# A change to a kernel

A Trainium2 kernel in Tile for eight cores. Each change is traced through the code before it is run; then its result is given, and at the end why.

## The inputs

From the reference program:

~~~python
D_MODEL = 1024
BATCH = 1
SEQ = 1024
DEPTH = 2
N_A_LAYERS = DEPTH // 2
N_B_LAYERS = DEPTH - N_A_LAYERS
HEAD_DIM = 64
MIX_WIDTH = D_MODEL
MEM_HEADS = 4
MEM_WIDTH = MEM_HEADS * HEAD_DIM
N_MEM = 256
LRU_WIDTH = MIX_WIDTH - MEM_WIDTH
LRU_BLOCKS = 6
LRU_BLOCK = LRU_WIDTH // LRU_BLOCKS
CONV_WIDTH = 4
LRU_C = 8.0
SWA_Q_HEADS = (MIX_WIDTH - MEM_WIDTH) // HEAD_DIM
SWA_KV_HEADS = 4
SWA_GROUP = SWA_Q_HEADS // SWA_KV_HEADS
KV_WIDTH = SWA_KV_HEADS * HEAD_DIM
WINDOW = 128
BLOCK = 128
ROPE_DIM = HEAD_DIM // 4
ROPE_THETA = 500000.0
D_FF = -(-8 * D_MODEL // (3 * 256)) * 256
A_IN_WIDTH = 2 * LRU_WIDTH + MEM_WIDTH
B_IN_WIDTH = SWA_Q_HEADS * HEAD_DIM + MEM_WIDTH
EPS = 1e-6
NEG_INF = -1e30
kernel_name = "hybrid_rglru_swa_sink_yoco"
_drawn_inputs = setup_float32
def setup_float32(seed: int = 0) -> dict:
    key = jax.random.key(0)
    ks = jax.random.split(key, 24)
    def nrm(k, shape, scale):
        return jax.random.normal(k, shape, dtype=jnp.float32) * scale
    def gain(k, shape):
        return 1.0 + 0.05 * jax.random.normal(k, shape, dtype=jnp.float32)
    u = jax.random.uniform(ks[14], (N_A_LAYERS, LRU_WIDTH), dtype=jnp.float32,
                           minval=0.81, maxval=0.998)
    a0 = jnp.sqrt(u)
    lru_lambda = jnp.log(a0) - jnp.log1p(-a0)
    return {
        "x": nrm(ks[0], (BATCH, SEQ, D_MODEL), 1.0),
        "mem": nrm(ks[1], (BATCH, N_MEM, D_MODEL), 1.0),
        "norm_mix_pre": gain(ks[2], (DEPTH, D_MODEL)),
        "norm_mix_post": gain(ks[3], (DEPTH, D_MODEL)),
        "norm_ffn_pre": gain(ks[4], (DEPTH, D_MODEL)),
        "norm_ffn_post": gain(ks[5], (DEPTH, D_MODEL)),
        "mem_norm": gain(ks[6], (D_MODEL,)),
        "w_mem_kv": nrm(ks[7], (DEPTH, D_MODEL, 2 * MEM_WIDTH), D_MODEL ** -0.5),
        "w_in_a": nrm(ks[8], (N_A_LAYERS, D_MODEL, A_IN_WIDTH), D_MODEL ** -0.5),
        "conv_w": nrm(ks[9], (N_A_LAYERS, CONV_WIDTH, LRU_WIDTH), CONV_WIDTH ** -0.5),
        "conv_b": nrm(ks[10], (N_A_LAYERS, LRU_WIDTH), 0.02),
        "w_gate_r": nrm(ks[11], (N_A_LAYERS, LRU_BLOCKS, LRU_BLOCK, LRU_BLOCK), LRU_BLOCK ** -0.5),
        "b_gate_r": nrm(ks[12], (N_A_LAYERS, LRU_WIDTH), 0.02),
        "w_gate_i": nrm(ks[13], (N_A_LAYERS, LRU_BLOCKS, LRU_BLOCK, LRU_BLOCK), LRU_BLOCK ** -0.5),
        "b_gate_i": nrm(ks[15], (N_A_LAYERS, LRU_WIDTH), 0.02),
        "lru_lambda": lru_lambda,
        "norm_kv": gain(ks[16], (D_MODEL,)),
        "w_kv_shared": nrm(ks[17], (D_MODEL, 2 * KV_WIDTH), D_MODEL ** -0.5),
        "w_in_b": nrm(ks[18], (N_B_LAYERS, D_MODEL, B_IN_WIDTH), D_MODEL ** -0.5),
        "sinks": nrm(ks[19], (N_B_LAYERS, SWA_Q_HEADS), 1.0),
        "w_out": nrm(ks[20], (DEPTH, MIX_WIDTH, D_MODEL), MIX_WIDTH ** -0.5),
        "w_ffn_in": nrm(ks[21], (DEPTH, D_MODEL, 2 * D_FF), D_MODEL ** -0.5),
        "w_ffn_out": nrm(ks[22], (DEPTH, D_FF, D_MODEL), D_FF ** -0.5),
    }
def setup_float32(seed=0):
    import zlib
    import numpy as np
    out = dict(_drawn_inputs(seed))
    spreads = {}
    factors = {'mem_norm': 2.816, 'b_gate_r': 8.0, 'b_gate_i': 7.689, 'sinks': 18.023, 'norm_kv': 7.444}
    for name, (base, spread) in spreads.items():
        noise = np.random.default_rng([zlib.crc32(name.encode()), seed]).standard_normal(out[name].shape)
        drawn = base * np.exp(spread * noise) if base else spread * noise
        out[name] = __import__('jax').numpy.asarray(drawn.astype(out[name].dtype))
    for name, factor in factors.items():
        out[name] = (out[name] * factor).astype(out[name].dtype)
    return out
def setup_inputs():
    return {k: jnp.asarray(v).astype(jnp.bfloat16) for k, v in setup_float32(0).items()}
~~~

## The kernel

This version passes the check below.

~~~python
from contextlib import ExitStack
import numpy as np
import ml_dtypes
from concourse import bass, mybir
from concourse.libnrt import PhysicalAddress
from concourse.replica_groups import get_dma_mask_from_physical, logical_to_physical_core_id
BF = mybir.dt.bfloat16
F32 = mybir.dt.float32
ALU = mybir.AluOpType
ACTF = mybir.ActivationFunctionType
AX = mybir.AxisListType
POOL = mybir.EngineType.Pool
G8 = [list(range(8))]
EPS = 1e-6
D = 1024
FF = 2816
FH = FF // 2
GROUPS = [(0, 4), (4, 4), (8, 3)]
def input_shard_spec():
    return {}
def _consts():
    bf = ml_dtypes.bfloat16
    ident = np.eye(128, dtype=np.float32).astype(bf)
    per = np.zeros((8, 128, 80), np.float32)
    for r in range(8):
        p, h = r // 2, r % 2
        for b in range(3):
            for s in range(8):
                on = 1.0 if (s % 2 == h and s < 2 * p) else 0.0
                i = b * 8 + s
                if s == 0:
                    per[r, :, i] = 0.0
                    per[r, :, 24 + i] = 0.0
                else:
                    per[r, :, i] = on
                    per[r, :, 24 + i] = 1.0 - on
                per[r, :, 48 + i] = on
        per[r, :, 72] = 0.5 if p == 0 else 0.0
        per[r, :, 73] = 1.0 if p > 0 else 0.0
        per[r, :, 74] = 1.0 - h
        per[r, :, 75] = float(h)
    q = np.arange(128)[:, None]
    c = np.arange(256)[None, :]
    rel = q + 128 - c
    ok = (rel >= 0) & (rel < 128)
    mask = np.zeros((8, 128, 256), np.float32)
    for r in range(8):
        o = ok & ((r > 0) | (c >= 128))
        mask[r] = np.where(o, 0.0, -1e30)
    inv = 1.0 / (500000.0 ** (np.arange(0, 16, 2, dtype=np.float32) / np.float32(16)))
    ang = np.arange(1024, dtype=np.float32)[:, None] * inv[None, :].astype(np.float32)
    cs, sn = np.cos(ang), np.sin(ang)
    rope = np.concatenate([cs, cs, sn, sn], axis=1).astype(np.float32)
    return ident, per, mask.astype(bf), rope
def kernel(tc, ins, outs):
    nc = tc.nc
    ident_np, per_np, mask_np, rope_np = _consts()
    c_ident = nc.inline_tensor(ident_np, name="c_ident")
    c_per = nc.inline_tensor(per_np, name="c_per")
    c_mask = nc.inline_tensor(mask_np, name="c_mask")
    c_rope = nc.inline_tensor(rope_np, name="c_rope")
    pid = nc.sync.partition_id()
    hh = pid % 2
    pp = pid // 2
    es = ExitStack()
    const = es.enter_context(tc.sbuf_pool(name="const", bufs=1))
    wts = es.enter_context(tc.sbuf_pool(name="wts", bufs=1))
    ffw = es.enter_context(tc.sbuf_pool(name="ffw", bufs=1))
    act = es.enter_context(tc.sbuf_pool(name="act", bufs=1))
    rcv = es.enter_context(tc.sbuf_pool(name="rcv", bufs=1))
    psA = es.enter_context(tc.psum_pool(name="psA", bufs=8))
    def bankA(name="bA"):
        return psA.tile([128, 512], F32, name=name, tag="bA")
    def bankAh(name="bAh"):
        return psA.tile([128, 1024], BF, name=name, tag="bA")
    def mm(out, l, r, start, stop, **k):
        return nc.tensor.matmul(out, lhsT=l, rhs=r, start=start, stop=stop, **k)
    SYNC = mybir.DependencyInfo(mybir.DependencyClass.Sync, mybir.DependencyReason.DATA)
    def behind(i, j):
        tc.add_manual_dep(i.ins, j.ins.name, SYNC, reason="pace loads")
    recent = []
    def ld(out, in_, pace=0, after=None):
        i = nc.sync.dma_start(out=out, in_=in_)
        if pace and len(recent) >= pace:
            behind(i, recent[-pace])
        if after is not None:
            behind(i, after)
        recent.append(i)
        return i
    carry_g = rcv.tile([128, 8, 6], F32, name="carry_g")
    rmix = rcv.tile([128, 2, D], BF, name="rmix")
    rhn = [rcv.tile([128, 8, 128], BF, name=f"rhn{l}") for l in range(2)]
    rff = [rcv.tile([128, D], BF, name=f"rff{l}") for l in range(2)]
    rkv = rcv.tile([128, 768], BF, name="rkv")
    rout = rcv.tile([128, 8, D], BF, name="rout")
    rdum = rcv.tile([128, 24], BF, name="rdum")
    mes = ExitStack()
    ma = mes.enter_context(tc.sbuf_pool(name="mixa", bufs=1))
    warm = const.tile([128, 1], F32, name="warm")
    nc.vector.memset(warm[:], 0.0)
    nc.scalar.preload_act_table_set("natural_log_exp_and_others")
    wz = const.tile([128, 512], BF, name="wz")
    nc.vector.memset(wz[:], 0.0)
    x2 = ma.tile([128, 2, D], BF, name="x2", tag="x2")
    xh = act.tile([128, D], BF, name="xh", tag="ho")
    xs = ins["x"][0]
    for t in range(2):
        ld(x2[:, t, :], xs[bass.ds(pp * 256 + t * 128, 128), :])
    ld(xh[0:3, :], xs[bass.ds((pp * 256 + 1021) % 1024, 3), :])
    sc = nc.scalar.dma_start
    ident = const.tile([128, 128], BF, name="ident")
    sc(out=ident[:], in_=c_ident[:, :])
    vA = const.tile([16, 128], BF, name="vA")
    vB = const.tile([56, 128], BF, name="vB")
    vC = const.tile([24, 128], BF, name="vC")
    sc(out=vA[:], in_=ins["norm_mix_pre"].rearrange("l (k p) -> (l k) p", p=128))
    sc(out=vB[0:24, :], in_=ins["conv_w"][0].rearrange("j (b p) -> (j b) p", p=128))
    gq = nc.gpsimd.dma_start
    for i, n in enumerate(["conv_b", "b_gate_r", "b_gate_i", "lru_lambda"]):
        gq(out=vB[24 + 6 * i:30 + 6 * i, :], in_=ins[n][0].rearrange("(b p) -> b p", p=128))
    gq(out=vB[48:56, :], in_=ins["mem_norm"].rearrange("(k p) -> k p", p=128))
    gq(out=vC[0:16, :], in_=ins["norm_ffn_pre"].rearrange("l (k p) -> (l k) p", p=128))
    gq(out=vC[16:24, :], in_=ins["norm_kv"].rearrange("(k p) -> k p", p=128))
    wA = wts.tile([128, 8, 1024], BF, name="wA0", tag="wA")
    wina = ins["w_in_a"][0].rearrange("(k p) c -> p k c", p=128)
    for kh in range(2):
        ld(wA[:, kh * 4:kh * 4 + 4, 0:384], wina[:, kh * 4:kh * 4 + 4, bass.ds(hh * 384, 384)])
    per = const.tile([128, 80], F32, name="per")
    ld(per[:], c_per[bass.ds(pid, 1), :, :].rearrange("o p c -> p (o c)"))
    wg = wts.tile([128, 2, 3, 128], BF, name="wg")
    ld(wg[:, 0], ins["w_gate_r"][0][bass.ds(hh * 3, 3)].rearrange("b i j -> i b j"))
    ld(wg[:, 1], ins["w_gate_i"][0][bass.ds(hh * 3, 3)].rearrange("b i j -> i b j"))
    mem = [act.tile([128, D], BF, name=f"mem{t}", tag="xn", bufs=2) for t in range(2)]
    for t in range(2):
        ld(mem[t][:], ins["mem"][0][t * 128:(t + 1) * 128, :])
    ld(wA[:, :, 384:768], wina[:, :, bass.ds(768 + hh * 384, 384)])
    wmkv = ins["w_mem_kv"]
    wmk0 = wts.tile([128, 8, 2, 128], BF, name="wmk0")
    ld(wmk0[:, :, 0, :], wmkv[0].rearrange("(k p) c -> p k c", p=128)[:, :, bass.ds(hh * 128, 128)])
    ld(wA[:, :, 768:896], wina[:, :, bass.ds(1536 + hh * 128, 128)])
    ld(wmk0[:, :, 1, :], wmkv[0].rearrange("(k p) c -> p k c", p=128)[:, :, bass.ds(256 + hh * 128, 128)])
    wO = wts.tile([128, 8, D], BF, name="wO0", tag="wO")
    ld(wO[:, 0:3, :], ins["w_out"][0][bass.ds(hh * 384, 384), :].rearrange("(k p) c -> p k c", p=128))
    ld(wO[:, 3, :], ins["w_out"][0][bass.ds(768 + hh * 128, 128), :])
    xo = act.tile([128, D], BF, name="xo")
    ld(xo[:], xs[bass.ds(pid * 128, 128), :])
    wM = wts.tile([128, 8, 512], BF, name="wM0", tag="wM")
    ld(wM[:], wmkv[1].rearrange("(k p) c -> p k c", p=128))
    gpost = [None] * 4
    def load_gpost(i, after=None):
        g = const.tile([128, D], BF, name=f"gpost{i}", tag="gpost", bufs=2)
        ld(g[:], ins["norm_mix_post" if i % 2 == 0 else "norm_ffn_post"][i // 2:i // 2 + 1, :].broadcast_to([128, D]),
           pace=2, after=after)
        gpost[i] = g
    def load_win(l, after={}):
        win = ffw.tile([128, 8, 2, FH], BF, name=f"win{l}", tag="win")
        src = ins["w_ffn_in"][l].rearrange("(k p) c -> p k c", p=128)
        i = 0
        for (t0, n) in GROUPS:
            for g in range(2):
                for kh in range(4):
                    ld(win[:, kh * 2:kh * 2 + 2, g, t0 * 128:(t0 + n) * 128],
                       src[:, kh * 2:kh * 2 + 2, bass.ds(g * FF + hh * FH + t0 * 128, n * 128)], pace=3,
                       after=after.get(i))
                    i += 1
        return win
    def load_wout(l, after=None):
        wout = ffw.tile([128, 11, D], BF, name=f"wou{l}", tag="wou")
        srco = ins["w_ffn_out"][l][bass.ds(hh * FH, FH), :].rearrange("(k p) c -> p k c", p=128)
        for a in range(0, 11, 2):
            b = min(a + 2, 11)
            ld(wout[:, a:b, :], srco[:, a:b, :], pace=2, after=after)
        return wout
    identf = const.tile([128, 128], F32, name="identf")
    onesf = const.tile([128, 128], F32, name="onesf")
    nc.gpsimd.memset(onesf[:], 1.0)
    mhalf = const.tile([128, 1], F32, name="mhalf")
    nc.gpsimd.memset(mhalf[:], -0.5)
    nc.gpsimd.tensor_copy(identf[:], ident[:])
    zz = const.tile([128, 256], F32, name="zz")
    nc.gpsimd.memset(zz[:], 0.0)
    diag = const.tile([128, 12, 128], BF, name="diag")
    def columns(v, n, name):
        ps = bankAh()
        nc.tensor.transpose(ps[:, 0:n], v[:], ident[0:n, 0:n])
        o = const.tile([128, n], F32, name=name)
        nc.vector.tensor_copy(o[:], ps[:, 0:n])
        return o
    uid = [0]
    last_junk = [None]
    def sq_sum(src, n=128):
        uid[0] += 1
        ss = act.tile([128, 4], F32, name=f"ss{uid[0]}", tag="ss", bufs=4)
        junk = act.tile([128, D], BF, name=f"jk{uid[0]}", tag="jk", bufs=1)
        o = 0
        for i, s in enumerate(src):
            w = s.shape[-1]
            nc.scalar.activation(junk[0:n, o:o + w], s, ACTF.Square, accum_out=ss[0:n, i:i + 1])
            o += w
        last_junk[0] = junk
        return ss
    def rstd_of(src, n=128):
        ss = sq_sum(src, n)
        r = act.tile([128, 1], F32, name=f"rs{uid[0]}", tag="rs", bufs=8)
        c = ss[0:n, 0:1]
        if len(src) == 3:
            nc.gpsimd.tensor_scalar(c, c, ss[0:n, 1:2], None, op0=ALU.add)
        if len(src) == 1:
            nc.gpsimd.tensor_scalar(c, c, float(D * EPS), None, op0=ALU.add)
        else:
            m = len(src) - 1
            nc.gpsimd.tensor_scalar(c, c, ss[0:n, m:m + 1], float(D * EPS), op0=ALU.add, op1=ALU.add)
        nc.gpsimd.tensor_tensor(r[0:n], ss[0:n, 0:1], mhalf[0:n], op=ALU.pow)
        return r
    def transposed(xn, n=128):
        o = []
        for a, b in ((0, 5), (5, 8)):
            ps = bankAh()
            for k in range(a, b):
                nc.tensor.transpose(ps[:, (k - a) * n:(k - a + 1) * n], xn[0:n, k * 128:(k + 1) * 128], ident[0:n, 0:n])
            o.append(ps[:, 0:(b - a) * n].rearrange("p (k t) -> p k t", k=b - a))
        return o
    def gain_evac(out, ps, g):
        nc.vector.tensor_tensor(out, ps, g.unsqueeze(2).broadcast_to(list(ps.shape)), op=ALU.mult)
    def gain_evac2(out, ps, g, both=False):
        gain_evac(out[:, 0:5, :], ps[0], g[:, 0:5])
        if both:
            gain_evac(out[:, 5:8, :], ps[1], g[:, 5:8])
            return
        for k in range(5, 8):
            nc.scalar.activation(out[:, k, :], ps[1][:, k - 5, :], ACTF.Copy, scale=g[:, k:k + 1])
    def keep_warm(src, n):
        ps = bankA()
        for i in range(n):
            mm(ps[:, 0:src.shape[-1]], wz[:, 0:128], src, True, True)
    HALF = [slice(0, 512), slice(512, 1024)]
    PART = [slice(0, 640), slice(640, 1024)]
    TRI = [slice(0, 512), slice(512, 768), slice(768, 1024)]
    def post(l, halves, base, outs_, parts=HALF):
        r = rstd_of([halves(i) for i in range(len(parts))])
        gm = act.tile([128, D], F32, name=f"gm{l}", tag="pt", bufs=1)
        for i, s in enumerate(parts):
            nc.vector.scalar_tensor_tensor(gm[:, s], halves(i), 32.0, gpost[l][:, s], op0=ALU.mult, op1=ALU.mult)
        def write(o, which=(0, 1)):
            for s in [PART[i] for i in which]:
                nc.vector.scalar_tensor_tensor(o[:, s], gm[:, s], r[:], base[:, s], op0=ALU.mult, op1=ALU.add)
        for o in outs_:
            write(o)
        return write
    def normed2(h):
        r = rstd_of([h[:, s] for s in PART])
        keep_warm(last_junk[0][:, 512:1024], 6)
        uid[0] += 1
        r32 = act.tile([128, 1], F32, name=f"rr{uid[0]}", tag="rs", bufs=8)
        xn = act.tile([128, D], BF, name=f"xn{uid[0]}", tag="xn", bufs=2)
        nc.vector.tensor_scalar(xn[:, 0:640], h[:, 0:640], r[:], 32.0, op0=ALU.mult, op1=ALU.mult)
        nc.gpsimd.tensor_scalar(r32[:], r[:], 32.0, None, op0=ALU.mult)
        nc.scalar.activation(xn[:, 640:1024], h[:, 640:1024], ACTF.Copy, scale=r32[:])
        return xn
    with tc.collective(
        replica_groups=G8,
        shared_outs=[carry_g[:], rmix[:], rhn[0][:], rhn[1][:], rff[0][:], rff[1][:], rkv[:], rout[:], rdum[:]],
        sems=8,
    ) as cc:
        S_CAR, S_MIX, S_HN0, S_HN1, S_FF0, S_FF1, S_KV, S_OUT = cc.sems
        def share_engines(base, target, node, want):
            ph = [logical_to_physical_core_id(base + r, node, trn_type="TRN2") for r in range(8)]
            masks = [get_dma_mask_from_physical(ph[r], ph[target]) for r in range(8)]
            load = [0] * 16
            res = {}
            for r in sorted(range(8), key=lambda r: (bin(masks[r]).count("1"), r)):
                es_ = sorted((e for e in range(16) if masks[r] >> e & 1), key=lambda e: (load[e], e))[:want]
                for e in es_:
                    load[e] += 1
                res[r] = es_
            return res
        def p2p(sem, fn, n=256, eng=16, gather=False):
            for arm in tc.SwitchCoreId([POOL], n=n):
                lg = arm.logical
                rank = lg % 8
                ps = arm.pa.phys
                used = 0
                todo = fn(rank)
                transfers = []
                for (target, src, dst, *want_) in todo:
                    pd = logical_to_physical_core_id(lg - rank + target, arm.node_id_4 & 1, trn_type="TRN2")
                    free = get_dma_mask_from_physical(ps, pd) & ~used
                    want = want_[0] if want_ else eng // len(todo)
                    es_ = [e for e in range(16) if free >> e & 1][:want]
                    if gather:
                        es_ = share_engines(lg - rank, target, arm.node_id_4 & 1, want)[rank]
                    m = sum(1 << e for e in es_)
                    used |= m
                    pa = PhysicalAddress.from_phys(pd)
                    transfers.append(bass.RemoteDMATransfer(
                        dma_engine_mask=m, srcs=[src],
                        dsts=[bass.Dst(dst, rid=pa.rid, pnc=pa.pnc, write_sem=sem.sem)],
                        alu_op=bass.HOSTGEN_ALU_COPY))
                if transfers:
                    cc.remote_dma_fused(transfers)
        def mem_scores(pool, q_of, k_of, nm_):
            ps = [bankA() for b in range(2)]
            for c in range(2):
                for b in range(2):
                    mm(ps[b][:, c * 256:(c + 1) * 256], q_of(b, c), k_of(b, c), True, True)
            return ps
        def mem_soft(pool, ps, nm_, pr):
            nm = pool.tile([128, 4], F32, name=nm_ + "nm")
            for b in range(2):
                nc.vector.tensor_reduce(nm[:, 2 * b:2 * b + 2], ps[b][:].rearrange("p (u m) -> p u m", u=2), axis=AX.X,
                                        op=ALU.max, negate=True)
            sm = pool.tile([128, 4], F32, name=nm_ + "sm")
            for u in range(4):
                nc.scalar.activation(pr[:, u, :], ps[u // 2][:, (u % 2) * 256:(u % 2 + 1) * 256], ACTF.Exp,
                                     bias=nm[:, u:u + 1], accum_out=sm[:, u:u + 1])
            return pr, sm
        def mem_scale(pr, sm):
            nc.vector.reciprocal(sm[:], sm[:])
            for u in range(4):
                nc.vector.tensor_scalar(pr[:, u, :], pr[:, u, :], sm[:, u:u + 1], None, op0=ALU.mult)
        def mem_out(pr, pT, v_of, out_of):
            pt = bankAh()
            for u in range(4):
                for m in range(2):
                    i = u * 2 + m
                    nc.tensor.transpose(pt[:, i * 128:(i + 1) * 128], pr[:, u, m * 128:(m + 1) * 128], ident[:])
            nc.vector.tensor_copy(pT.rearrange("p a b -> p (a b)"), pt[:])
            po = bankA()
            for c in range(2):
                for b in range(2):
                    for m in range(2):
                        mm(po[b * 64:(b + 1) * 64, c * 128:(c + 1) * 128], v_of(b, c, m), pT[:, (b * 2 + c) * 2 + m, :],
                           m == 0, m == 1)
            nc.scalar.copy(out_of, po[:, 0:256])
        def rows_diag(rs, widths, name):
            out = []
            for i, (r, w) in enumerate(zip(rs, widths)):
                dg = ma.tile([128, 128], F32, name=f"{name}d{i}", tag="dg", bufs=3)
                nc.vector.tensor_scalar(dg[0:w, 0:w], identf[0:w, 0:w], r[0:w], 32.0, op0=ALU.mult, op1=ALU.mult)
                out.append(dg)
            return out
        def rows(dgs, widths):
            ps = bankA()
            o = 0
            for dg, w in zip(dgs, widths):
                mm(ps[:, o:o + w], onesf[0:w, :], dg[0:w, 0:w], True, True)
                o += w
            return ps
        man = tc.manual_schedule(engines={mybir.EngineType.PE, mybir.EngineType.DVE, mybir.EngineType.Activation, POOL})
        man.__enter__()
        pack = ffw.tile([128, 11, D], BF, name="pack", tag="wou")[:].rearrange("p a b -> p (a b)")
        hn = pack[:, 0:2080].rearrange("p (k t) -> p k t", k=8)
        xr = ma.tile([128, 3, 260], BF, name="xr")
        xc = ma.tile([128, 3, 256], BF, name="xc")
        memT = pack[:, 2080:4128].rearrange("p (k t) -> p k t", k=8)
        R0 = ma.tile([128, 260], F32, name="R0")
        keep_warm(wz[:], 9)
        rx = [None] * 3
        xt = []
        ssh = act.tile([128, 1], F32, name="ssh")
        jh = act.tile([128, D], F32, name="jh", tag="f")
        rx[0] = act.tile([128, 1], F32, name="rsh")
        nc.vector.scalar_tensor_tensor(jh[0:3, :], xh[0:3, :], 1.0, xh[0:3, :], op0=ALU.mult, op1=ALU.mult, accum_out=ssh[0:3, :])
        for t in range(2):
            rx[1 + t] = rstd_of([x2[:, t, :]])
            xt.append(transposed(x2[:, t, :]))
            if t == 0:
                vecA = columns(vA, 16, "vecA")
                g_mix = [vecA[:, 0:8], vecA[:, 8:16]]
                gain_evac2(hn[:, :, 3:131], xt[0], g_mix[0], both=True)
        nc.gpsimd.tensor_scalar(ssh[0:3, :], ssh[0:3, :], float(D * EPS), None, op0=ALU.add)
        nc.gpsimd.tensor_tensor(rx[0][0:3], ssh[0:3, :], mhalf[0:3], op=ALU.pow)
        hps = bankAh()
        for k in range(8):
            nc.tensor.transpose(hps[:, k * 4:k * 4 + 3], xh[0:3, k * 128:(k + 1) * 128], ident[0:3, 0:3])
        gain_evac2(hn[:, :, 131:259], xt[1], g_mix[0])
        gain_evac(hn[:, :, 0:3], hps[:, 0:32].rearrange("p (k t) -> p k t", k=8)[:, :, 0:3], g_mix[0])
        keep_warm(wz[:], 4)
        vec = columns(vB, 56, "vecB")
        g_mem = vec[:, 48:56]
        v8 = vec[:, 0:48].rearrange("p (g b) -> p g b", g=8)
        sel = const.tile([128, 8, 3], F32, name="sel")
        nc.vector.tensor_scalar(sel[:], v8[:, :, 0:3], per[:, 74:75], None, op0=ALU.mult)
        nc.vector.scalar_tensor_tensor(sel[:], v8[:, :, 3:6], per[:, 75:76], sel[:], op0=ALU.mult, op1=ALU.add)
        cb, b_r, b_i, lam = (sel[:, 4 + i, :] for i in range(4))
        xr_ps = []
        def proj_xr(b):
            ps = bankA()
            for k in range(8):
                mm(ps[:, 0:259], wA[:, k, b * 128:(b + 1) * 128], hn[:, k, 0:259], k == 0, k == 7)
            xr_ps.append(ps)
        def scale_xr(b):
            nc.vector.tensor_tensor(xr[:, b, 0:259], xr_ps[b][:, 0:259], R0[:, 0:259], op=ALU.mult)
        dgx = rows_diag(rx, (3, 128, 128), "R0")
        for b in range(3):
            for j in range(4):
                i = j * 3 + b
                e = nc.gpsimd if (b, j) in ((1, 2), (1, 3), (2, 0), (2, 1), (2, 2), (2, 3)) else nc.vector
                e.tensor_scalar(diag[:, i, :], ident[:], sel[:, j, b:b + 1], None, op0=ALU.mult)
        rm = [None] * 2
        mt = [None] * 2
        proj_xr(0)
        psR = rows(dgx, (3, 128, 128))
        proj_xr(1)
        rm[0] = rstd_of([mem[0][:]])
        l1 = const.tile([128, 3], F32, name="l1")
        nc.scalar.activation(l1[:], lam, ACTF.Abs)
        nc.scalar.activation(l1[:], l1[:], ACTF.Exp, scale=-1.0)
        nc.scalar.activation(l1[:], l1[:], ACTF.Ln, bias=1.0)
        nc.scalar.activation(R0[:, 0:3], psR[:, 0:3], ACTF.Copy, scale=per[:, 73:74])
        nc.scalar.copy(R0[:, 3:259], psR[:, 3:259])
        rm[1] = rstd_of([mem[1][:]])
        nc.gpsimd.memset(rout[:], 0.0)
        nc.scalar.activation(warm[:], warm[:], ACTF.Tanh)
        ls4 = const.tile([128, 3], F32, name="ls4")
        hb = const.tile([128, 6], F32, name="hb")
        nc.vector.tensor_scalar(hb[:].rearrange("p (g b) -> p g b", g=2), sel[:, 5:7, :], 0.5, None, op0=ALU.mult)
        def f32tile(tag, name, **k):
            return act.tile([128, D], F32, name=name, tag=tag, **k)[:, 0:768].rearrange("p (b t) -> p b t", b=3)
        tr = ma.tile([128, 3, 256], BF, name="tr")
        ti = ma.tile([128, 3, 256], BF, name="ti")
        av = f32tile("h", "av", bufs=2)
        uu = f32tile("h", "uu", bufs=2)
        mu = f32tile("pt", "mu")
        hl = f32tile("f", "hl")
        srs = ma.tile([128, 3], F32, name="srs")
        csend = ma.tile([128, 6], F32, name="csend")
        def conv(b):
            ps2 = bankA()
            for j in range(4):
                mm(ps2[:, 0:256], diag[:, j * 3 + b, :], xr[:, b, j:j + 256], j == 0, j == 3)
            nc.vector.tensor_scalar(xc[:, b, :], ps2[:, 0:256], cb[:, b:b + 1], None, op0=ALU.add)
        def gates(b):
            ps = bankA()
            for gi in range(2):
                mm(ps[:, gi * 256:gi * 256 + 256], wg[:, gi, b, :], xc[:, b, :], True, True)
            nc.scalar.activation(tr[:, b, :], ps[:, 0:256], ACTF.Tanh, bias=hb[:, b:b + 1], scale=0.5,
                                 accum_out=srs[:, b:b + 1])
            nc.scalar.activation(av[:, b, :], tr[:, b, :], ACTF.Exp, bias=ls4[:, b:b + 1], scale=ls4[:, b:b + 1])
            nc.scalar.activation(ti[:, b, :], ps[:, 256:512], ACTF.Tanh, bias=hb[:, 3 + b:4 + b], scale=0.5)
        def gate_fin(b):
            m = mu[:, b, :]
            nc.vector.scalar_tensor_tensor(m, av[:, b, :], -1.0, av[:, b, :], op0=ALU.mult, op1=ALU.mult)
            nc.vector.tensor_scalar(m, m, -1.0, 1.0, op0=ALU.max, op1=ALU.add)
            nc.vector.scalar_tensor_tensor(uu[:, b, :], ti[:, b, :], 1.0, xc[:, b, :], op0=ALU.add, op1=ALU.mult)
        nc.vector.tensor_scalar(ls4[:], lam, 0.0, None, op0=ALU.min)
        nc.vector.tensor_tensor(ls4[:], ls4[:], l1[:], op=ALU.subtract)
        nc.vector.tensor_scalar(ls4[:], ls4[:], 4.0, None, op0=ALU.mult)
        gps = []
        gts = []
        gg = ma.tile([128, 3, 256], BF, name="gg")
        yT = ma.tile([128, 4, 256], BF, name="yT")
        def gate_proj(b):
            ps = bankA()
            for k in range(8):
                mm(ps[:, 0:256], wA[:, k, 384 + b * 128:512 + b * 128], hn[:, k, 3:259], k == 0, k == 7)
            gps.append(ps)
        def gate_in(b):
            gt = ma.tile([128, 256], F32, name="gt", tag="gt", bufs=3)
            nc.vector.tensor_tensor(gt[:], gps[b][:, 0:256], R0[:, 3:259], op=ALU.mult)
            gts.append(gt)
        def mem_up(t):
            gain_evac(memT[:, 0:5, t * 128:(t + 1) * 128], mt[t][0], g_mem[:, 0:5])
            gain_evac(memT[:, 5:8, t * 128:(t + 1) * 128], mt[t][1], g_mem[:, 5:8])
        scale_xr(0)
        conv(0)
        scale_xr(1)
        proj_xr(2)
        gates(0)
        conv(1)
        scale_xr(2)
        gate_proj(0)
        gates(1)
        conv(2)
        gate_proj(1)
        gates(2)
        gate_proj(2)
        mt[0] = transposed(mem[0][:])
        psq = bankA()
        for k in range(8):
            mm(psq[:, 0:256], wA[:, k, 768:896], hn[:, k, 3:259], k == 0, k == 7)
        mt[1] = transposed(mem[1][:])
        keep_warm(wz[:], 7)
        gate_fin(0)
        gate_fin(1)
        dgm = rows_diag(rm, (128, 128), "Rm")
        sg = ma.tile([128, 3], F32, name="sg")
        nc.vector.scalar_tensor_tensor(sg[:], srs[:], 256.0, ls4[:], op0=ALU.add, op1=ALU.mult)
        nc.scalar.activation(csend[:, 0:3], sg[:], ACTF.Exp)
        gate_fin(2)
        for b in range(3):
            nc.scalar.activation(mu[:, b, :], mu[:, b, :], ACTF.Sqrt, scale=0.25)
        for b in range(3):
            gate_in(b)
        def mult_u(b, e):
            nc.vector.tensor_tensor(mu[:, b, 0:1], mu[:, b, 0:1], per[:, 72:73], op=ALU.max)
            e.tensor_tensor(uu[:, b, :], uu[:, b, :], mu[:, b, :], op=ALU.mult)
        def scan0(b):
            nc.vector.tensor_tensor_scan(hl[:, b, :], av[:, b, :], uu[:, b, :], 0.0, op0=ALU.mult, op1=ALU.add)
        mult_u(0, nc.vector)
        mult_u(1, nc.gpsimd)
        scan0(0)
        mult_u(2, nc.vector)
        scan0(1)
        scan0(2)
        cl = nc.vector.tensor_copy(csend[:, 3:6].unsqueeze(2), hl[:, :, 255:256])
        inc = cc.remote_dma_broadcast_einops(carry_g[:], csend[:], remote_sem=S_CAR, repeat="R p f -> S p R f")
        for b in range(3):
            nc.scalar.activation(gg[:, b, :], gts[b][:], ACTF.Gelu_apprx_tanh)
        nc.scalar.preload_act_table_set("exp_and_others")
        mem_up(0)
        mem_up(1)
        psRm = rows(dgm, (128, 128))
        Rm = act.tile([128, 260], F32, name="Rm")
        nc.vector.tensor_copy(Rm[:, 0:256], psRm[:, 0:256])
        mkT0 = ma.tile([128, 256], F32, name="mkT0")
        mv0 = ma.tile([128, 2, 128], BF, name="mv0")
        mqT = ma.tile([128, 256], F32, name="mqT")
        nc.vector.scalar_tensor_tensor(mqT[:], psq[:, 0:256], 0.125, R0[:, 3:259], op0=ALU.mult, op1=ALU.mult)
        psk = bankA()
        for k in range(8):
            mm(psk[:, 0:256], wmk0[:, k, 0, :], memT[:, k, :], k == 0, k == 7)
        nc.vector.tensor_tensor(mkT0[:], psk[:, 0:256], Rm[:, 0:256], op=ALU.mult)
        psc = mem_scores(ma, lambda b, c: mqT[b * 64:(b + 1) * 64, c * 128:(c + 1) * 128],
                         lambda b, c: mkT0[b * 64:(b + 1) * 64, :], "m0")
        psv0 = bankA()
        for t in range(2):
            for k in range(8):
                mm(psv0[:, t * 128:t * 128 + 128], memT[:, k, t * 128:(t + 1) * 128], wmk0[:, k, 1, :],
                   k == 0, k == 7)
        keep_warm(wz[:], 6)
        pr, sm = mem_soft(ma, psc, "m0", pack[:, 4128:5152].rearrange("p (u m) -> p u m", u=4))
        for t in range(2):
            nc.vector.tensor_scalar(mv0[:, t, :], psv0[:, t * 128:t * 128 + 128], rm[t][:], 32.0,
                                    op0=ALU.mult, op1=ALU.mult)
        cc.wait_inc(S_CAR, inc, acquire=[carry_g[:]])
        ca = ma.tile([128, 3, 8], F32, name="ca")
        cbt = ma.tile([128, 3, 8], F32, name="cbt")
        v3 = lambda o: per[:, o:o + 24].rearrange("p (b s) -> p b s", b=3)
        nc.vector.tensor_tensor(ca[:], carry_g[:, :, 0:3].rearrange("p s b -> p b s"), v3(0), op=ALU.mult)
        nc.vector.tensor_tensor(cbt[:], carry_g[:, :, 3:6].rearrange("p s b -> p b s"), v3(48), op=ALU.mult)
        nc.vector.tensor_tensor(ca[:], ca[:], v3(24), op=ALU.add)
        cs = ma.tile([128, 3, 8], F32, name="cs")
        nc.vector.tensor_tensor_scan(cs[:].rearrange("p b s -> p (b s)"), ca[:].rearrange("p b s -> p (b s)"),
                                     cbt[:].rearrange("p b s -> p (b s)"), 0.0, op0=ALU.mult, op1=ALU.add)
        def scan1(b, e):
            nc.vector.tensor_tensor_scan(hl[:, b, :], av[:, b, :], uu[:, b, :], cs[:, b, 7:8], op0=ALU.mult, op1=ALU.add)
            e.tensor_tensor(yT[:, b, :], hl[:, b, :], gg[:, b, :], op=ALU.mult)
        scan1(0, nc.gpsimd)
        nc.vector.reciprocal(sm[:], sm[:])
        for u in range(4):
            nc.scalar.activation(pr[:, u, :], pr[:, u, :], ACTF.Copy, scale=sm[:, u:u + 1])
        scan1(1, nc.gpsimd)
        scan1(2, nc.vector)
        keep_warm(wz[:], 3)
        mem_out(pr, pack[:, 5152:6176].rearrange("p (u m) -> p u m", u=8), lambda b, c, m: mv0[:, m, b * 64:(b + 1) * 64], yT[:, 3, :])
        part = ma.tile([128, 2, D], BF, name="part", tag="x2")
        cps = []
        psw = [[bankA() for n in range(2)] for t in range(2)]
        for t in range(2):
            for n in range(2):
                for k in range(4):
                    mm(psw[t][n][:], yT[:, k, t * 128:(t + 1) * 128], wO[:, k, n * 512:(n + 1) * 512], k == 0, k == 3)
                cps.append((nc.vector.tensor_copy if n == 0 else nc.scalar.copy)(part[:, t, HALF[n]], psw[t][n][:]))
        p2p(S_MIX, lambda r: [(r - r % 2 + t, part[:, t, :], rmix[:, r % 2, :]) for t in range(2)], n=128)
        load_gpost(0, after=cl)
        win0 = load_win(0, after={12: cps[-2]})
        mkT1 = act.tile([128, 2, 256], BF, name="mkT1")
        mv1 = act.tile([128, 2, 256], BF, name="mv1")
        psk = bankA()
        for j in range(2):
            for k in range(8):
                mm(psk[:, j * 256:(j + 1) * 256], wM[:, k, j * 128:(j + 1) * 128], memT[:, k, :], k == 0, k == 7)
        psv = bankA()
        for t in range(2):
            for k in range(8):
                mm(psv[:, t * 256:(t + 1) * 256], memT[:, k, t * 128:(t + 1) * 128], wM[:, k, 256:512],
                   k == 0, k == 7)
        vec = columns(vC, 24, "vecC")
        g_ffn = [vec[:, 0:8], vec[:, 8:16]]
        g_kv = vec[:, 16:24]
        r32m = act.tile([128, 2], F32, name="r32m")
        for t in range(2):
            nc.gpsimd.tensor_scalar(r32m[:, t:t + 1], rm[t][:], 32.0, None, op0=ALU.mult)
        Rm_, psk_, psv_ = Rm, psk, psv
        def mem1_up():
            nc.vector.tensor_tensor(mkT1[:], psk_[:].rearrange("p (j t) -> p j t", j=2),
                                    Rm_[:, 0:256].unsqueeze(1).broadcast_to([128, 2, 256]), op=ALU.mult)
            for t in range(2):
                nc.scalar.activation(mv1[:, t, :], psv_[:, t * 256:(t + 1) * 256], ACTF.Copy, scale=r32m[:, t:t + 1])
        cc.wait_inc(S_MIX, 16, acquire=[rmix[:]])
        mes.close()
        keep_warm(wz[:], 14)
        mixed = act.tile([128, D], F32, name="mixed", tag="f")
        for s in PART:
            nc.vector.tensor_tensor(mixed[:, s], rmix[:, 0, s], rmix[:, 1, s], op=ALU.add)
        h1 = act.tile([128, D], F32, name="h1", tag="h", bufs=2)
        post(0, lambda i: mixed[:, PART[i]], xo, [h1], parts=PART)
        def ffn(l, h_in, win, S_HN, S_FF, fp, later):
            xn = normed2(h_in)
            hT = fp.tile([128, 8, 128], BF, name=f"hT{l}")
            gain_evac2(hT, transposed(xn), g_ffn[l])
            p2p(S_HN, lambda r: [(r ^ 1, hT[:], rhn[l][:])], n=128)
            if l == 0:
                mem1_up()
            mids = []
            wout = None
            for who, src in enumerate((hT, rhn[l])):
                if who == 1:
                    cc.wait_inc(S_HN, 16, acquire=[rhn[l][:]])
                mid = fp.tile([128, 11, 128], BF, name=f"mid{l}{who}")
                for (t0, n) in GROUPS:
                    pg = bankA()
                    pu = bankA()
                    for i in range(n):
                        f = (t0 + i) * 128
                        for g, ps in enumerate((pg, pu)):
                            for k in range(8):
                                m_ = mm(ps[:, i * 128:(i + 1) * 128], win[:, k, g, f:f + 128], src[:, k, :],
                                        k == 0, k == 7)
                                if wout is None:
                                    wout = later(m_)
                    sl = fp.tile([128, 512], BF, name="sl", tag="sl", bufs=2)
                    nc.scalar.activation(sl[:, 0:n * 128], pg[:, 0:n * 128], ACTF.Silu)
                    nc.vector.tensor_tensor(mid[:, t0:t0 + n, :].rearrange("p a b -> p (a b)"), sl[:, 0:n * 128],
                                            pu[:, 0:n * 128], op=ALU.mult)
                mids.append(mid)
            if l == 0:
                nc.scalar.preload_act_table(ACTF.Exp)
            fpart = fp.tile([128, D], BF, name=f"fp{l}")
            def outp(mid, evac):
                for c in TRI:
                    w = c.stop - c.start
                    ps = bankA()
                    for k in range(11):
                        mm(ps[:, 0:w], mid[:, k, :], wout[:, k, c], k == 0, k == 10)
                    evac(c, ps[:, 0:w])
            outp(mids[1], lambda c, ps: nc.scalar.copy(fpart[:, c], ps))
            p2p(S_FF, lambda r: [(r ^ 1, fpart[:], rff[l][:])], n=128)
            cc.wait_inc(S_FF, 16, acquire=[rff[l][:]])
            f = act.tile([128, D], F32, name=f"f{l}", tag="f")
            outp(mids[0], lambda c, ps: nc.vector.tensor_tensor(f[:, c], ps, rff[l][:, c], op=ALU.add))
            if l == 0:
                keep_warm(wz[:], 8)
            return f
        L1 = {}
        def later0(m_):
            w = load_wout(0, after=m_)
            load_gpost(1)
            wkv = wts.tile([128, 8, 512], BF, name="wkv", tag="wM")
            ld(wkv[:], ins["w_kv_shared"].rearrange("(k p) c -> p k c", p=128), pace=2)
            wB = wts.tile([128, 8, 1024], BF, name="wB", tag="wA")
            for i in range(4):
                ld(wB[:, 2 * i:2 * i + 2], ins["w_in_b"][0].rearrange("(k p) c -> p k c", p=128)[:, 2 * i:2 * i + 2], pace=2)
            wO1 = wts.tile([128, 8, D], BF, name="wO1", tag="wO")
            for i in range(4):
                ld(wO1[:, 2 * i:2 * i + 2, :],
                   ins["w_out"][1][256 * i:256 * i + 256, :].rearrange("(g d) c -> d g c", d=128), pace=2)
            rope = const.tile([128, 32], F32, name="rope")
            ld(rope[:], c_rope[bass.ds(pid * 128, 128), :], pace=2)
            msk = const.tile([128, 256], BF, name="msk")
            ld(msk[:], c_mask[bass.ds(pid, 1), :, :].rearrange("o p c -> p (o c)"), pace=2)
            snk = const.tile([128, 12], BF, name="snk")
            ld(snk[:], ins["sinks"][0:1, :].broadcast_to([128, 12]), pace=2)
            L1.update(wkv=wkv, wB=wB, wO1=wO1, rope=rope, msk=msk, snk=snk)
            return w
        with tc.sbuf_pool(name="ff0", bufs=1, reuse_waits="tile") as fp:
            f0 = ffn(0, h1, win0, S_HN0, S_FF0, fp, later0)
            load_gpost(2)
            win1 = load_win(1)
        wkv, wB, wO1, rope, msk, snk = (L1[k] for k in ("wkv", "wB", "wO1", "rope", "msk", "snk"))
        h2 = act.tile([128, D], F32, name="h2", tag="h", bufs=2)
        h2b = act.tile([128, D], BF, name="h2b", tag="xn", bufs=2)
        write_h = post(1, lambda i: f0[:, TRI[i]], h1, [h2b], parts=TRI)
        with tc.sbuf_pool(name="mixb", bufs=1, reuse_waits="tile") as mb:
            snf = mb.tile([128, 12], F32, name="snf")
            nsk = mb.tile([128, 12], F32, name="nsk")
            nc.gpsimd.tensor_copy(snf[:], snk[:])
            nc.gpsimd.tensor_scalar(nsk[:], snf[:], -1.0, None, op0=ALU.mult)
            r2 = rstd_of([h2b[:, s] for s in PART])
            xt = transposed(h2b[:])
            hk = mb.tile([128, 8, 128], BF, name="hk")
            hq = mb.tile([128, 8, 128], BF, name="hq")
            gain_evac2(hk, xt, g_kv)
            gain_evac2(hq, xt, g_mix[1])
            rk = mb.tile([128, 2], F32, name="rk")
            rops = mb.tile([128, 2, 32], F32, name="rops")
            for i, f in enumerate((32.0, 4.0)):
                nc.gpsimd.tensor_scalar(rk[:, i:i + 1], r2[:], f, None, op0=ALU.mult)
                nc.gpsimd.tensor_scalar(rops[:, i, :], rope[:], r2[:], f, op0=ALU.mult, op1=ALU.mult)
            def do_rope(ps, H, i, dst):
                A = mb.tile([128, 8, 16], F32, name="rA", tag="rA", bufs=2)
                B = mb.tile([128, 8, 16], F32, name="rB", tag="rB", bufs=2)
                A, B = A[:, 0:H], B[:, 0:H]
                nc.vector.tensor_tensor(A, ps[:, :, 0:16], rops[:, i, 0:16].unsqueeze(1).broadcast_to([128, H, 16]), op=ALU.mult)
                nc.vector.tensor_tensor(B, ps[:, :, 0:16], rops[:, i, 16:32].unsqueeze(1).broadcast_to([128, H, 16]), op=ALU.mult)
                nc.vector.tensor_tensor(dst[:, :, 0:8], A[..., 0:8], B[..., 8:16], op=ALU.subtract)
                nc.vector.tensor_tensor(dst[:, :, 8:16], A[..., 8:16], B[..., 0:8], op=ALU.add)
            heads = lambda ap: ap.rearrange("p (h d) -> p h d", d=64)
            def proj(src, w, c0, n):
                ps = bankA()
                for k in range(8):
                    mm(ps[:, 0:n], src[:, k, :], w[:, k, c0:c0 + n], k == 0, k == 7)
                return ps
            kvx = mb.tile([128, 768], BF, name="kvx")
            ksb = mb.tile([128, 256], BF, name="ksb")
            qsb = mb.tile([128, 1024], BF, name="qsb")
            qT = mb.tile([128, 8, 128], BF, name="qT")
            oT = mb.tile([128, 8, 128], BF, name="oT")
            def q_up(j0, j1, eng):
                ps = bankAh()
                for j in range(j0, j1):
                    nc.tensor.transpose(ps[:, (j - j0) * 128:(j - j0 + 1) * 128], qsb[:, j * 128:(j + 1) * 128], ident[:])
                eng(qT[:, j0:j1, :].rearrange("p a b -> p (a b)"), ps[:, 0:(j1 - j0) * 128])
            def q_in(ps, c0):
                nc.vector.tensor_scalar(qsb[:, c0:c0 + 256], ps[:, 0:256], rk[:, 1:2], None, op0=ALU.mult)
                do_rope(heads(ps[:, 0:256]), 4, 1, heads(qsb[:, c0:c0 + 256]))
            psk = proj(hk, wkv, 0, 256)
            write_h(h2, (0,))
            nc.vector.tensor_scalar(ksb[:], psk[:, 0:256], rk[:, 0:1], None, op0=ALU.mult)
            do_rope(heads(psk[:, 0:256]), 4, 0, heads(ksb[:]))
            psv = proj(hk, wkv, 256, 256)
            nc.scalar.activation(kvx[:, 512:768], psv[:, 0:256], ACTF.Copy, scale=rk[:, 0:1])
            write_h(h2, (1,))
            psq0 = proj(hq, wB, 0, 256)
            kt = bankAh()
            for n in range(4):
                for d in range(2):
                    nc.tensor.transpose(kt[d * 64:(d + 1) * 64, n * 128:(n + 1) * 128], ksb[:, n * 64:(n + 1) * 64], ident[:])
            nc.vector.tensor_copy(kvx[:, 0:512], kt[:, 0:512])
            p2p(S_KV, lambda r: [((r + 1) % 8, kvx[:], rkv[:])], n=256, eng=8)
            q_in(psq0, 0)
            psq1 = proj(hq, wB, 256, 256)
            q_in(psq1, 256)
            psm_ = proj(hq, wB, 768, 256)
            nc.scalar.activation(qsb[:, 768:1024], psm_[:, 0:256], ACTF.Copy, scale=rk[:, 1:2])
            psq2 = proj(hq, wB, 512, 256)
            q_up(6, 8, nc.scalar.copy)
            psc = mem_scores(mb, lambda b, c: qT[b * 64:(b + 1) * 64, 6 + c, :],
                             lambda b, c: mkT1[b * 64:(b + 1) * 64, c, :], "m1")
            q_up(0, 4, nc.vector.tensor_copy)
            prb = ffw.tile([128, 11, D], BF, name="pack1", tag="wou")[:].rearrange("p a b -> p (a b)")[:, 0:4096].rearrange(
                "p (h m) -> p h m", h=16)
            nmx = mb.tile([128, 16], F32, name="nmx")
            sme = mb.tile([128, 16], F32, name="sme")
            es_ = mb.tile([128, 16], F32, name="es")
            rsm = mb.tile([128, 16], F32, name="rsm")
            osb = mb.tile([128, 1024], BF, name="osb")
            sps = {3: psc}
            def scores_own(i):
                ps = [bankA() for b in range(2)]
                sps[i] = ps
                for b in range(2):
                    mm(ps[b][:], ident[:], msk[:].unsqueeze(1).broadcast_to([128, 2, 256]), True, False, skip_group_check=True)
                scores_half(i, kvx, 128, False)
            def scores_half(i, kk, off, last):
                for c in range(2):
                    for b in range(2):
                        h = 4 * i + 2 * c + b
                        kv = h // 3
                        o = c * 256 + off
                        mm(sps[i][b][:, o:o + 128], qT[b * 64:(b + 1) * 64, h // 2, :],
                           kk[b * 64:(b + 1) * 64, kv * 128:(kv + 1) * 128], False, last and c == 1, skip_group_check=True)
            def soft_max(i):
                for b in range(2):
                    cs_ = slice(4 * i + b, 4 * i + b + 3, 2)
                    nc.vector.tensor_reduce(nmx[:, cs_], sps[i][b][:].rearrange("p (h m) -> p h m", h=2), axis=AX.X,
                                            op=ALU.max, negate=True)
                if i < 3:
                    cs_ = slice(4 * i, 4 * i + 4)
                    nc.vector.tensor_tensor(nmx[:, cs_], nmx[:, cs_], nsk[:, cs_], op=ALU.min)
                    nc.gpsimd.tensor_tensor(es_[:, cs_], snf[:, cs_], nmx[:, cs_], op=ALU.add)
            def soft_exp(i):
                for b in range(2):
                    for c in range(2):
                        h = 4 * i + 2 * c + b
                        nc.scalar.activation(prb[:, h, :], sps[i][b][:, c * 256:(c + 1) * 256], ACTF.Exp,
                                             bias=nmx[:, h:h + 1], accum_out=sme[:, h:h + 1])
                if i < 3:
                    nc.scalar.activation(es_[:, 4 * i:4 * i + 4], es_[:, 4 * i:4 * i + 4], ACTF.Exp)
            def pv(i, eng):
                pt = bankAh()
                for u in range(4):
                    for m in range(2):
                        j = u * 2 + m
                        nc.tensor.transpose(pt[:, j * 128:(j + 1) * 128], prb[:, 4 * i + u, m * 128:(m + 1) * 128], ident[:])
                pT = mb.tile([128, 8, 128], BF, name="pT", tag="pT", bufs=2)
                eng(pT[:].rearrange("p a b -> p (a b)"), pt[:])
                cs_ = slice(4 * i, 4 * i + 4)
                if i < 3:
                    nc.gpsimd.tensor_tensor(sme[:, cs_], sme[:, cs_], es_[:, cs_], op=ALU.add)
                nc.vector.reciprocal(rsm[:, cs_], sme[:, cs_])
                po = bankA()
                for u in range(4):
                    kv = (4 * i + u) // 3
                    for m in range(2):
                        if i == 3:
                            v = mv1[:, m, u * 64:(u + 1) * 64]
                        else:
                            v = (rkv, kvx)[m][:, 512 + kv * 64:512 + (kv + 1) * 64]
                        mm(po[:, u * 64:(u + 1) * 64], pT[:, u * 2 + m, :], v, m == 0, m == 1)
                nc.vector.tensor_tensor(heads(osb[:, i * 256:(i + 1) * 256]), heads(po[:, 0:256]),
                                        rsm[:, cs_].unsqueeze(2).broadcast_to([128, 4, 64]), op=ALU.mult)
            def o_up(i, eng):
                ps = bankAh()
                for j in range(2):
                    nc.tensor.transpose(ps[:, j * 128:(j + 1) * 128], osb[:, (2 * i + j) * 128:(2 * i + j + 1) * 128], ident[:])
                eng(oT[:, 2 * i:2 * i + 2, :].rearrange("p a b -> p (a b)"), ps[:, 0:256])
            soft_max(3)
            scores_own(0)
            soft_exp(3)
            q_in(psq2, 512)
            cc.wait_inc(S_KV, 8, acquire=[rkv[:]])
            scores_half(0, rkv, 0, True)
            soft_max(0)
            soft_exp(0)
            q_up(4, 6, nc.vector.tensor_copy)
            scores_own(1)
            scores_half(1, rkv, 0, True)
            soft_max(1)
            soft_exp(1)
            pv(3, nc.vector.tensor_copy)
            scores_own(2)
            scores_half(2, rkv, 0, True)
            keep_warm(wz[:], 3)
            soft_max(2)
            soft_exp(2)
            pv(0, nc.vector.tensor_copy)
            o_up(3, nc.vector.tensor_copy)
            keep_warm(wz[:], 3)
            pv(1, nc.vector.tensor_copy)
            o_up(0, nc.vector.tensor_copy)
            keep_warm(wz[:], 3)
            pv(2, nc.vector.tensor_copy)
            o_up(1, nc.scalar.copy)
            psm = [bankA() for n in range(2)]
            def w_out(j, n, first, last):
                mm(psm[n][:], oT[:, j, :], wO1[:, j, n * 512:(n + 1) * 512], first, last)
            for j in (6, 7, 0, 1, 2, 3):
                for n in range(2):
                    w_out(j, n, j == 6, False)
            o_up(2, nc.vector.tensor_copy)
            for n in range(2):
                for j in (4, 5):
                    w_out(j, n, False, j == 5)
            keep_warm(wz[:], 8)
            h3 = act.tile([128, D], F32, name="h3", tag="h", bufs=2)
            post(2, lambda i: psm[i][:], h2, [h3])
        def later1(m_):
            w = load_wout(1, after=m_)
            load_gpost(3)
            return w
        with tc.sbuf_pool(name="ff1", bufs=1, reuse_waits="tile") as fp:
            for step in range(2):
                p2p(S_OUT, lambda r: [(r, wz[:, 0:8], rdum[:, 8 * step:8 * step + 8], 16)] if r else [], n=256)
            f1 = ffn(1, h3, win1, S_HN1, S_FF1, fp, later1)
        ho = act.tile([128, D], BF, name="ho", tag="ho")
        post(3, lambda i: f1[:, TRI[i]], h3, [ho], parts=TRI)
        man.__exit__(None, None, None)
        p2p(S_OUT, lambda r: [(0, ho[:], rout[:, r, :], 4)], n=256, gather=True)
        cc.wait_inc(S_OUT, 32, acquire=[rout[:]])
    for i in range(4):
        (nc.sync if i % 2 == 0 else nc.scalar).dma_start(
            out=outs[0][0, i * 256:(i + 1) * 256, :].rearrange("(r p) f -> p r f", p=128), in_=rout[:, 2 * i:2 * i + 2, :])
    es.close()
~~~

## The check

Each version is built for the chip and then run in the instruction-level simulator with its race detector on. The run must end, and the outputs must be finite and agree with the reference within bounds. A version can fail by a data race, a semaphore race, a deadlock, NaN or inf, wrong values, a read of memory that it has not written, or a refusal by the build. The simulator fills memory that was never written with NaN and refuses most reads of bytes that still belong to an earlier tile. Tile gives a tile its slot at its first write; tiles of one tag take their slots in the order in which the code first writes them, while other ready work may be reordered; a deadlock over slots is found when the kernel is built. The race detector takes semaphore waits and drains, with what follows from them, as order. Queue order serves between TensorE's matmuls and transposes, except in the row-tile case below; on another engine it does not order a compute instruction's write after an earlier compute instruction's read, whatever the distance. It also counts as data races, when nothing orders them, two engines on one PSUM bank and 32-partition quadrant, reads included; two matmuls from different row tiles of one tiling mode into one bank and quadrant; and two Pool instructions in which different Q7 cores both read or both write the same 16 partitions, the cores being counted from each operand's start partition. A wait on an engine's compute instruction covers its earlier compute instructions. Most reads of SBUF or PSUM bytes last written under another tensor's name are refused, padding included.

## Change 1, to the kernel above

~~~diff
--- before.py
+++ after.py
@@ -93,7 +93,7 @@
     rff = [rcv.tile([128, D], BF, name=f"rff{l}") for l in range(2)]
     rkv = rcv.tile([128, 768], BF, name="rkv")
     rout = rcv.tile([128, 8, D], BF, name="rout")
-    rdum = rcv.tile([128, 24], BF, name="rdum")
+    rdum = rcv.tile([128, 16], BF, name="rdum")
     mes = ExitStack()
     ma = mes.enter_context(tc.sbuf_pool(name="mixa", bufs=1))
     warm = const.tile([128, 1], F32, name="warm")
@@ -269,7 +269,9 @@
             load = [0] * 16
             res = {}
             for r in sorted(range(8), key=lambda r: (bin(masks[r]).count("1"), r)):
-                es_ = sorted((e for e in range(16) if masks[r] >> e & 1), key=lambda e: (load[e], e))[:want]
+                al = [e for e in range(16) if masks[r] >> e & 1]
+                st = len(al) // want
+                es_ = [al[(r + i * st) % len(al)] for i in range(want)]
                 for e in es_:
                     load[e] += 1
                 res[r] = es_
~~~

### Trace

1. Hunk 1 narrows `rdum` in pool `rcv` (bufs 1) from [128, 24] to [128, 16] BF, that is from 48 to 32 bytes per partition. Hunk 2, inside `share_engines`, replaces the load-ordered pick of engines by `al`, `st` and a strided pick `al[(r + i * st) % len(al)]`. It touches only the DMA engine masks of the `gather=True` send, and so the increments on S_OUT. No PSUM bank, tag or wait line is edited.

2. Is `rdum` accessed past column 16? The writer is `p2p(S_OUT, lambda r: [(r, wz[:, 0:8], rdum[:, 8 * step:8 * step + 8], 16)] if r else [], n=256)` with `for step in range(2)`. Step 0 writes 0:8 and step 1 writes 8:16, the exact end. The other mention is `rdum[:]` in `shared_outs`, which follows the shape. Source and destination are both [128, 8], 16 bytes. Nobody reads `rdum`. Columns 16:24 had no writer or reader, so hunk 1 takes nothing away, and the two writes remain disjoint.

3. Does the smaller tile shift anything badly? It is the last tile allocated in `rcv`; the footprint can only shrink. A row of 32 bytes is a multiple of every element size used, so later starts stay aligned. All ranks build the same tile shapes, so the destination is at the same place on every core.

4. What does S_OUT need? `cc.wait_inc(S_OUT, 32, acquire=[rout[:]])` runs on every rank. Ranks 1 to 7 get two self-sends with want 16: 16 + 16 = 32. Rank 0 skips them and gets eight gather sends with want 4: 8 × 4 = 32. The unchanged constants elsewhere count likewise: S_KV sends on 8 engines and waits 8; S_MIX gets two sends of 8 and waits 16. So each gather mask must hold exactly four distinct bits.

5. Can the strided pick repeat an engine? Four positions r, r+st, r+2st, r+3st modulo L, with L = len(al), st = L // 4. For L at least 4, 3·st is below L and st is at least 1, so the four differ modulo L.
 With L = 16, st = 4: r = 0 gives positions 0, 4, 8, 12; r = 3 gives 3, 7, 11, 15; r = 7 gives 7, 11, 15, 3.
 With L = 8, st = 2: r = 0 gives 0, 2, 4, 6; r = 7 gives 7, 1, 3, 5.
 With L = 6, st = 1: r = 5 gives 5, 0, 1, 2. With L = 4, all four are taken.

6. Could L be below 4? Then st = 0, the same engine is taken four times, and `m = sum(1 << e for e in es_)` becomes 4·2^e, a wrong single bit. The mask function's body is not printed. The earlier slice `[:want]` would have taken fewer than four engines for such a rank, and rank 0 would have fallen short of 32. That version ended its run, so every rank's mask to rank 0 has at least four bits. Both pick from `masks[r] >> e & 1`, so the allowed set is the same. The zero stride is not reached.

7. Does the balance matter to correctness? `load` is still incremented but no longer read by the pick. With full masks, ranks 0 to 7 use every engine twice; with L = 8 the spread depends on the masks. Sharing an engine number among senders does not change the count: by the SDMA engine page of the Trainium skill, completion is the full semaphore count. The wait takes all 32, never an intermediate value, so completion order among engines is immaterial.

8. Is a non-contiguous mask legal? `dma_engine_mask=m` takes a bit mask, and `p2p` builds others by filtering a routing mask with `& ~used`, so no adjacency is written into this code. The Trainium skill does not state a rule on adjacency for these transfers. Destinations `rout[:, r, :]` are disjoint by rank, and the source `ho` is unchanged. The order of the early `nc.gpsimd.memset(rout[:], 0.0)` before the sends, through the exchanges and waits, is unaffected by which engines carry the last transfer.

9. Names: `al` and `st` are local to `share_engines`; `es_` remains a list stored in `res[r]`; `want` is 4 from the tuple, so `//` has no zero divisor. `range(want)` yields four entries on every iteration, and the rank-indexed result is computed alike for each arm.

10. Forecast: no fault stands. The riskiest new access is the gather into `rout` with the strided masks, closed by `st = len(al) // want`, which keeps the four picks distinct and the total at 32. The remaining doubt is only an unseen rule on mask shape. A pass is expected.

Verdict before the run: it passes the check (chance of passing: 92 in 100).

### Result

The version passed the check.

## Why change 1 passed

A near version failed with a data race:

~~~text
concourse.bass_interp.WorkerRaceCondition: Worker process crashed during simulation: 2 (exit code 1), 3 (exit code 1), 7 (exit code 1), 8 (exit code 1)
Worker 2 raised bass_rust.RaceCondition: Multi-core race on rdum_122: prior op issued by core 1, current op issued by core 1 (detected on core 1)
WRITE(rdum_122) without proper synchronization with prior op WRITE(rdum_122) that updates collective_7_88 to 16, but this WRITE only waited on collective_7_88 >= 0.
[cut]
~~~

From that version to this one:

~~~diff
--- before.py
+++ after.py
@@ -94,5 +94,5 @@
     rkv = rcv.tile([128, 768], BF, name="rkv")
     rout = rcv.tile([128, 8, D], BF, name="rout")
-    rdum = rcv.tile([128, 8], BF, name="rdum")
+    rdum = rcv.tile([128, 16], BF, name="rdum")
     mes = ExitStack()
     ma = mes.enter_context(tc.sbuf_pool(name="mixa", bufs=1))
@@ -855,5 +855,5 @@
         with tc.sbuf_pool(name="ff1", bufs=1, reuse_waits="tile") as fp:
             for step in range(2):
-                p2p(S_OUT, lambda r: [(r, wz[:, 0:8], rdum[:], 16)] if r else [], n=256)
+                p2p(S_OUT, lambda r: [(r, wz[:, 0:8], rdum[:, 8 * step:8 * step + 8], 16)] if r else [], n=256)
             f1 = ffn(1, h3, win1, S_HN1, S_FF1, fp, later1)
         ho = act.tile([128, D], BF, name="ho", tag="ho")
~~~

The easiest place to break is `rdum`, which the change narrows from 24 to 16 columns. On ranks 1 to 7 two self-sends are issued on S_OUT, and nothing orders the second behind the first.

The near version gave `rdum` 8 columns and sent to `rdum[:]` in both trips. Its message names WRITE against WRITE on `rdum_122`, both issued by core 1. The prior op updates `collective_7_88` to 16, while the current one "only waited on collective_7_88 >= 0". S_OUT is the last of eight semaphores, so index 7 fits.

Here `rdum[:, 8 * step:8 * step + 8]` writes 0:8 and then 8:16, exactly filling the 16 columns, so no shared byte needs an order. The rule comes from the message; the DMA page of the Trainium skill agrees that two DMAs on one engine are not ordered.

The count holds too. Two sends of 16 engines give 32 on ranks 1 to 7. On rank 0, eight gather sends of four give 32. `st = len(al) // want` keeps the four picks distinct for any list of at least four engines. A shorter list would have left the earlier slice short of the announced 32, which is waited for by the kernel's end at the latest, and the earlier kernel passed.

The trace in hindsight. Step 2 decided it: the two slices end exactly at column 16 and stay disjoint. It did not say that the two self-sends have no order between them; the near version's message supplies that. Steps 4 to 6 closed the other risk, the total of 32, and their recounted picks are right.

Step 4 is false in "runs on every rank": by default `cc.wait_inc` executes nothing. It declares the count, and later accesses to `rout`, and at the latest the kernel's end, wait for 32.

Step 6 rested on the unprinted body of the mask function, but its inference from the earlier passing run is sound. Step 8 left open whether masks with gaps are accepted; the pass settles that for this build and simulator. A chip run: not run.

To carry over. When a scratch target of several unordered remote sends is narrowed, check that every send still has its own bytes inside the new width. When engine picks change, check that each mask keeps the number of distinct bits that the announced count assumes.
